# A change to a kernel

A Trainium2 kernel in raw Bass. Each change is traced through the code before it is run; then its result is given, and at the end why.

## The inputs

From the reference program:

~~~python
D_MODEL = 1024
BATCH = 1
SEQ = 256
DEPTH = 2
N_META = 16
D_ATTN = 512
D_REC = 512
D_MIX = D_ATTN + D_REC
ATTN_HEADS = 4
ATTN_HEAD_DIM = 64
V_HEAD_DIM = 2 * ATTN_HEAD_DIM
ROPE_DIM = ATTN_HEAD_DIM // 4
ROPE_THETA = 500000.0
REC_BLOCKS = 8
REC_BLOCK_DIM = D_REC // REC_BLOCKS
CONV_WIDTH = 4
LRU_C = 8.0
D_FF = -(-8 * D_MODEL // (3 * 256)) * 256
Q_BLOCK = 128
EPS = 1e-6
N_IN = 3 * D_ATTN + 2 * D_REC
GRID_W = 64
CTX_LEN = 256
NEG_INF = -1e30
MIX_WIDTH = D_MODEL
A_GROUPS = 4
A_CHUNK = 128
A_WIDTH = MIX_WIDTH // 2
A_GDIM = A_WIDTH // A_GROUPS
B_HEADS = 8
B_WIDTH = MIX_WIDTH - A_WIDTH
B_HDIM = B_WIDTH // B_HEADS
NA_ROWS = 8
NA_COLS = 16
NA_QCB = NA_COLS
NA_KCB = 2 * NA_COLS
C_HEADS = 16
C_KV_HEADS = 4
C_HDIM = D_MODEL // C_HEADS
C_QBLOCK = 128
ROPE_THETA_2 = 10000.0
D_FF_2 = 2816
CONV_W = 3
N_EVEN = (DEPTH + 1) // 2
N_ODD = DEPTH // 2
IN_AB = 2 * A_WIDTH + 3 * B_WIDTH
IN_C = (C_HEADS + 2 * C_KV_HEADS) * C_HDIM
_drawn_inputs = setup_inputs
def setup_inputs(seed=0):
    out = dict(first_inputs(seed))
    for name, value in second_inputs(seed + 1).items():
        if name != "x":
            out[name + "_2"] = value
    return out
def setup_inputs(seed=0):
    import zlib
    import numpy as np
    out = dict(_drawn_inputs(seed))
    spreads = {}
    factors = {'q_norm_g': 5.636,
     'k_norm_g': 4.985,
     'lambda_q2': 4.035,
     'subln_g': 3.866,
     'b_rg': 8.0,
     'b_ig': 8.0,
     'rec_norm_g': 3.589,
     'norm_ffn_g': 3.559,
     'a_b_s_2': 46.448,
     'a_v_g_2': 64.0,
     'b_rpb_2': 64.0,
     'c_q_g_2': 64.0,
     'c_k_g_2': 64.0,
     'conv_b_2': 52.867,
     'ctx_2': 3.201,
     'c_ctx_2': 3.305,
     'b_ada_2': 8.0,
     'norm_g_2': 6.278}
    for name, (base, spread) in spreads.items():
        noise = np.random.default_rng([zlib.crc32(name.encode()), seed]).standard_normal(out[name].shape)
        drawn = base * np.exp(spread * noise) if base else spread * noise
        out[name] = __import__('jax').numpy.asarray(drawn.astype(out[name].dtype))
    for name, factor in factors.items():
        out[name] = (out[name] * factor).astype(out[name].dtype)
    return out
~~~

## The kernel

This version passes the check below. Parts that the changes do not touch are left out, as marked.

~~~python
import math
from contextlib import ExitStack
import numpy as np
import concourse.bass as bass
from concourse import mybir
F32 = mybir.dt.float32
F32R = mybir.dt.float32r
ACT = mybir.ActivationFunctionType
ALU = mybir.AluOpType
AX_X = mybir.AxisListType.X
P = 128
D = 1024
KD = D // P
META = 16
SEQ = 256
CTX = 256
T1 = META + SEQ
T2 = SEQ + CTX
# ... lines 19 to 54 left out
    ident = np.eye(P, dtype=np.float32)
    ones = np.ones((P, P), np.float32)
# ... lines 57 to 60 left out
    both = np.concatenate([ident, ones, bones, spread], 1)
# ... lines 62 to 71 left out
    mirror = np.kron(np.eye(2, dtype=np.float32), np.eye(64, dtype=np.float32)[::-1])
    second = np.concatenate([c2, s2, window, rotation(32, 64, 64), mirror], 1)
    return both, first, second
def parameter_layout():
    at, n = {}, 0
# ... lines 77 to 88 left out
        at[name] = (n, w)
# ... lines 90 to 93 left out
def program(nc, hT, ctxT, params, lamv, wgate, wsb, rpb, c_both, c_first, c_second,
            w_in1, w_out1, w_gu1, w_dn1, w_ada, w_in2, w_out2, w_qkv, w_outc, w_up2, w_dn2, out):
    ctx = ExitStack()
    with ctx:
# ... lines 98 to 100 left out
        def S(name):
            if name not in sems:
                sems[name] = ctx.enter_context(nc.semaphore(name))
            return sems[name]
# ... lines 105 to 111 left out
        Y = sb("Y", 4096)
        tmp = sb("tmp", 5120)
# ... lines 114 to 116 left out
        small = sb("small", 64)
# ... lines 118 to 122 left out
        with nc.sbuf_tensor("big", [P, 2 * FH * 512], F32) as big:
# ... lines 124 to 126 left out
        PA = ctx.enter_context(nc.psum_tensor("PA", [P, 4, 512], F32))
        PB = ctx.enter_context(nc.psum_tensor("PB", [P, 4, 512], F32))
        def tiles(t, start, n, width):
            return t[:, start:start + n * width].rearrange("p (n w) -> p n w", w=width)
        H = tiles(H_t, 0, KD, TH)
        XH, XL = tiles(XH_t, 0, KD, 512), tiles(XL_t, 0, KD, 512)
        XHf = tiles(XH_t.bitcast(F32), 0, KD, 512)
# ... lines 134 to 138 left out
        ident, ones, bones = cboth[:, 0:128], cboth[:, 128:256], cboth[:, 256:384]
# ... lines 140 to 161 left out
        class Linear:
            def __init__(self, kind, src, n, T, rhs, ready, dst=None, tile0=0, kt=KD, ada=None, layer=0):
# ... lines 164 to 179 left out
                self.d0 = take("of_dve", {"add": n * self.outs, "glu": n, "conv": n * self.outs}.get(kind, 0))
                self.h0 = take("hid", n if kind in ("glu", "conv") else 0)
                self.c0 = take("conv", n if kind == "conv" else 0)
                self.next = None
# ... lines 184 to 189 stand in the diff
            def tile(self, i, s, q):
                return self.t0 + self.tps * s + q + 1 + i * (self.step * self.tps)
# ... lines 192 to 194 left out
            def place(self, s, q):
                return (self.u0 + (self.tps * s + q) * self.units) % UNITS * UNIT
# ... lines 197 to 223 left out
        XV = (XH, XL)
# ... lines 225 to 228 left out
        prj2 = tiles(big, 0, 20, 512)
        lins = []
        def linear(*a, **k):
            L = Linear(*a, **k)
            if lins:
                lins[-1].next, L.prev = L, lins[-1]
            lins.append(L)
            return L
        plan = []
# ... lines 238 to 255 left out
            def value(self, name, k):
                return {"n_sq": self.q0 + k + 1, "n_acc": self.a0 + k, "n_pe": self.d0 + k + 1, "n_xn": self.x0 + k + 1,
                        "post": self.p0 + k + 1, "x_ready": self.xr0 + (k + 1) * len(self.groups)}[name]
        def ffn(l, T, kind, w_up, w_dn, dst, ready, ada_up=False, ada_down=False):
            for hf in range(2):
# ... lines 261 to 264 left out
                dn = linear(down_kind, w_dn[l], KD, T, ACTV, lambda k, h0=up.h0: ("hid", h0 + k + 1), dst=dst, kt=FH,
                            tile0=KD * hf, ada=ada_chunks(KD) if ada_down else None)
# ... lines 267 to 273 left out
        def norm(writers, *a, **k):
            n = Norm(*a, alone=not writers, direct=a[0] == "pre" and a[3] is H2, **k)
            for w in writers:
                w.stat = n
            plan.append(("norm", n))
            return n
        writers = []
        for l in range(2):
            n = norm(writers, "pre", l, T1, H1, [(0, T1, ("mixg", l), None)])
            rdy = tiles_ready(n)
            for tile0, n in ((0, 2), (4, 2), (8, 6)):
                a = linear("copy", w_in1[l], n, T1, XV, rdy, dst=prj1, tile0=tile0,
                           ada=ada_chunks(2) if l and tile0 == 0 else None)
# ... lines 287 to 290 left out
            writers = [linear("add", w_out1[l], 2, T1, XV, lambda k, x0=x0: ("x_ready", x0 + (k + 2 if k < 4 else 1)),
                              dst=H1, ada=ada_chunks(2)),
                       linear("add", w_out1[l], 2, T1, XV, all_ready(), dst=H1, tile0=4, ada=ada_chunks(2))]
# ... lines 294 to 300 left out
        for l in range(2):
            both = [(0, SEQ, (l, 0, A_MIX), (0, 0)), (SEQ, T2, (l, 1, A_MIX), (0, 1))]
            T = T2 if l == 0 else SEQ
# ... lines 304 to 321 stand in the diff
            n = norm([n], "pre", l, T, H2, groups)
            w = ffn(l, T, "conv", w_up2, w_dn2, YV, tiles_ready(n), ada_up=l == 0, ada_down=l == 0)
            if l == 0:
                plan.append(("turn", ada_at[0] // 2 - 1))
# ... lines 326 to 384 left out
        window = cphase[:, 512:768].unsqueeze(1)
        rot2 = cphase[:, 768:896]
        mirror = cphase[:, 896:1024]
# ... lines 388 to 398 stand in the diff
            return (prj2[:, 4 * g:4 * g + 4, 0:SEQ], 4) if g < 2 else (prj2[:, 8:10, :], 2)
        def m3_SQ(g):
            return tiles(big, 6144 + g * 1024, m3_group(g)[1], SEQ if g < 2 else T2)
# ... lines 402 to 476 left out
        def _(pe):
# ... lines 478 to 484 left out
            def linear_pe(L):
# ... lines 486 to 491 left out
                def body(i, s):
# ... lines 493 to 506 left out
                    for oo in range(L.outs):
# ... lines 508 to 510 left out
                        if first(i, o, 4):
                            if L.prev and not L.loop:
                                name, value = L.prev.evacuated(L.prev.n * L.prev.outs - 4 + o)
                                pe.wait_ge(S(name), value)
                        else:
# ... lines 516 to 519 left out
                            elif oo == 0:
                                pe.wait_ge(S("of_act"), L.a0 + s - 1 + i * L.step)
                            else:
                                pe.wait_ge(S("of_dve"), L.d0 + s - 1 + i * L.step)
                        for n in range(L.kt):
                            k = L.order[n]
                            if s == 0 and oo == 0:
                                name, value = L.ready(k)
                                pe.wait_ge(S(name), value)
                            c = w + k * P
                            for m, (W, X) in enumerate(((WH_t, hi), (WH_t, lo), (WL_t, hi))):
# ... lines 531 to 536 stand in the diff
            def norm_pe(n):
                if n.direct:
                    if n.r0:
                        pe.wait_ge(S("n_rt"), n.r0)
                    for k in range(KD):
                        pe.wait_ge(S("n_sq"), n.value("n_sq", k))
# ... lines 543 to 576 left out
            def mix1_pe(l):
# ... lines 578 to 613 left out
                def scores(u):
                    if u >= 2:
                        pe.wait_ge(S("at_m"), 9 * l + u - 1)
                    for c in range(2):
                        r = slice(64 * c, 64 * c + 64)
                        ps = PA[:, 2 * (u % 2) + c, :]
                        if u < 8:
                            h, qb = divmod(u, 2)
                            nk = 128 * qb + 128
                            mm = pe.matmul(ps[:, 0:nk], QQ[r, h, 128 * qb:128 * qb + 128], KK[r, h, 0:nk],
                                           start=True, stop=True)
                        else:
                            for h in range(4):
                                mm = pe.matmul(ps[32 * h:32 * h + 32, 0:T1], QQ[r, h, T1 - TAIL:T1], KK[r, h, :],
                                               start=True, stop=True)
                    mm.then_inc(S("at_s"), 1)
                def turn(u):
                    h, qb = divmod(u, 2)
                    pe.wait_ge(S("at_a"), 9 * l + u + 1)
                    if qb == 0 and h >= 2:
                        pe.wait_ge(S("at_ev"), 5 * l + h - 1)
                    for kb in range(qb + 1 if u < 8 else 3):
                        n = min(128, T1 - 128 * kb)
                        mm = pe.transpose(PB[0:n, h % 2, 128 * (qb + kb):128 * (qb + kb) + 128],
                                          m1_A[u % 2][:, 128 * kb:128 * kb + n], ident)
                    mm.then_inc(S("at_T"), 1)
                def values(h):
# ... lines 641 to 643 left out
                    at = m1_AT[h % 2]
# ... lines 645 to 664 left out
                values(4)
                pe.wait_ge(S("o_sq"), l + 1)
                row_sums(PB[:, 0, :], ones[:, 0:32], TB, "o_sum")
# ... lines 668 to 728 stand in the diff
                    for i in range(4):
                        mm = pe.transpose(PA[:, n, i * 128:(i + 1) * 128], prj2[:, 16 + i, n * 128:(n + 1) * 128], ident)
# ... lines 731 to 754 stand in the diff
                        mm = pe.matmul(ps[:, i, 0:SEQ], rotg2[g // 2], m3_group(g)[0][:, i, 0:SEQ], start=True, stop=True)
                    mm.then_inc(S("m3_rot"), 1)
                pe.wait_ge(S("of_act"), before.a0 + before.n * before.outs)
# ... lines 758 to 774 left out
                for g in range(3):
# ... lines 776 to 782 left out
                    for j in range(4):
                        r = slice(32 * j, 32 * j + 32)
                        o = (PB, PA, PB)[g][:, j, 0:SEQ]
                        pe.matmul(o, spread[r, :], m3_RH[g][r, :], start=True, stop=False)
# ... lines 787 to 803 stand in the diff
                if what == "linear":
# ... lines 805 to 817 left out
        def _(dve):
            count = [0]
            def link(ins):
                count[0] += 1
                ins.then_inc(S("dve_chain"), 1)
                dve.wait_ge(S("dve_chain"), count[0])
# ... lines 824 to 836 left out
            def linear_dve(L):
# ... lines 838 to 842 left out
                def body(i, s):
                    todo = L.freed(i, s)
                    def splits(q):
                        for x in todo[q]:
                            split_lo(*x)
                    if L.kind == "add":
                        for q in range(L.outs):
# ... lines 850 to 852 left out
                            dve.tensor_tensor(L.dst[:, k, 0:T], L.dst[:, k, 0:T], PA[:, (L.b0 + o) % 4, 0:T],
                                              ALU.add).then_inc(S("of_dve"), 1)
# ... lines 855 to 860 left out
                            else:
                                splits(q)
                    elif L.kind == "copy":
                        for q in range(L.outs):
# ... lines 865 to 870 stand in the diff
                        dve.wait_ge(S("out_ready"), L.tile(i, s, 1))
                        dve.tensor_tensor(glu_p[s % 2], glu_g[s % 2], PA[:, (L.b0 + 2 * s + 1) % 4, 0:T],
# ... lines 873 to 905 left out
            def norm_dve(n):
# ... lines 907 to 917 left out
                def scale(k):
# ... lines 919 to 921 left out
                    for a, b, gain, _ in n.groups:
                        g = pcol(gain, k) if isinstance(gain[0], str) else modc(*gain, k)
                        ins = dve.scalar_tensor_tensor(xnb[k % 4][:, a:b], n.src[:, k, a:b], g, rt[:, a:b],
                                                       ALU.mult, ALU.mult)
                    ins.then_inc(S("n_xn"), 1)
                def low(k):
                    for g, (a, b, _, shift) in enumerate(n.groups):
                        dve.wait_ge(S("n_hi"), n.h0 + k * len(n.groups) + g + 1)
                        if shift is None:
                            ins = dve.tensor_tensor(XL[:, k, a:b], xnb[k % 4][:, a:b], XHf[:, k, a:b], ALU.subtract)
                        else:
                            ins = dve.scalar_tensor_tensor(XL[:, k, a:b], xnb[k % 4][:, a:b], shiftc(n.l, shift, k),
# ... lines 934 to 1056 left out
            def mix1_dve(l):
# ... lines 1058 to 1076 left out
                def negmax(u):
                    nk = 128 * (u % 2) + 128 if u < 8 else T1
                    dve.wait_ge(S("at_s"), 9 * l + u + 1)
                    for c in range(2):
                        ps, p = PA[:, 2 * (u % 2) + c, 0:nk], m1_P[u % 2][:, c, 0:nk]
                        if u == 8:
                            mask = tail_mask
                        elif u % 2:
                            ps, p = (x.rearrange("p (b k) -> p b k", k=128) for x in (ps, p))
                            mask = cphase[:, M0:M0 + 2 * T1].rearrange("p (b k) -> p b k", k=T1)[:, :, 0:128]
                        else:
                            mask = tri
                        ins = dve.tensor_tensor_reduce(p, ps, mask, -0.125, 3.0e38, ALU.add, ALU.min,
                                                       mn[u % 2][:, c:c + 1])
                    ins.then_inc(S("at_m"), 1)
# ... lines 1092 to 1113 left out
                dve.reciprocal(m1_row[0], m1_row[0]).then_inc(S("o_rc"), 1)
                dve.wait_ge(S("o_rh"), l + 1)
                dve.tensor_tensor(RL[0], m1_row[0], RHf[0], ALU.subtract).then_inc(S("o_row"), 1)
                def o_low(h):
                    dve.wait_ge(S("o_hi"), 4 * l + h + 1)
                    dve.tensor_tensor(XL[:, h, 0:T1], OB[:, h, :], XHf[:, h, 0:T1], ALU.subtract).then_inc(S("x_ready"), 1)
                for h in range(4):
                    dve.wait_ge(S("o_bc"), 4 * l + h + 1)
                    dve.scalar_tensor_tensor(OB[:, h, :], OB[:, h, :], gsub[:, l:l + 1], o_bank(h)[:, 0:T1],
                                             ALU.mult, ALU.mult).then_inc(S("o_n"), 1)
# ... lines 1124 to 1192 stand in the diff
                last.then_inc(S("rotg2"), 1)
                dve.wait_ge(S("of_act"), qkv2.a0 + qkv2.n * qkv2.outs)
# ... lines 1195 to 1202 left out
                for g in range(3):
# ... lines 1204 to 1211 left out
                    dve.reciprocal(m3_row[g], m3_row[g]).then_inc(S("m3_rc"), 1)
# ... lines 1213 to 1216 left out
                for g in range(3):
                    dve.wait_ge(S("m3_bc"), g + 1)
# ... lines 1219 to 1225 stand in the diff
                elif what == "norm":
                    norm_dve(x)
# ... lines 1228 to 1238 left out
        def _(act):
            count = [0]
            def link(ins):
                count[0] += 1
                ins.then_inc(S("act_chain"), 1)
                act.wait_ge(S("act_chain"), count[0])
# ... lines 1245 to 1253 left out
            def square(n, k, src):
# ... lines 1255 to 1261 left out
                if k == 0:
                    if n.index:
                        act.wait_ge(S("n_sum"), n.index)
                    dst = acc
                else:
                    if k >= 3:
                        act.wait_ge(S("n_acc"), n.value("n_acc", k - 2))
                    dst = sqb[k % 2]
                act.activation(dst[:, 0:n.T], src, ACT.Square).then_inc(S("n_sq"), 1)
            def linear_act(L):
# ... lines 1272 to 1274 left out
                def body(i, s):
# ... lines 1276 to 1278 left out
                    def splits(q):
                        for x in todo[q]:
                            split_hi(*x)
                    if L.ada is not None:
# ... lines 1283 to 1285 left out
                        if half == 1:
# ... lines 1287 to 1290 left out
                            act.activation(ada_rows, PB[:, 1, 0:256], ACT.Copy).then_inc(S("ada_row"), 1)
                    if L.kind in ("copy", "add"):
                        for q in range(L.outs):
                            done(q)
                            if L.kind == "copy":
                                o = L.outs * s + q
                                k = (0 if L.kt == FH else L.tile0) + o + i * (L.outs * st)
# ... lines 1298 to 1303 stand in the diff
                                if not last:
                                    splits(q)
                                act.wait_ge(S("of_dve"), L.d0 + L.outs * s + q + 1)
# ... lines 1307 to 1318 left out
                    elif L.kind == "conv":
                        if not first(i, s, 2) or L.tile0:
                            act.wait_ge(S("hid"), L.h0 + s - 1 + i * st)
                        for x in range(2):
# ... lines 1323 to 1325 left out
                            act.activation(conv[s % 2][x][:, 0:T], PA[:, (L.b0 + o) % 4, 0:T], ACT.Identity,
                                           bias=biasv(L.layer)[:, bass.ds(c, 1)],
                                           scale=tapv(L.layer, 1)[:, bass.ds(c, 1)]).then_inc(S("conv_mid"), 1)
# ... lines 1329 to 1431 left out
            def mix1_act(l, before):
# ... lines 1433 to 1449 left out
                def exps(u):
                    nk = 128 * (u % 2) + 128 if u < 8 else T1
                    act.wait_ge(S("at_m"), 9 * l + u + 1)
                    for c in range(2):
                        p = m1_P[u % 2][:, c, 0:nk]
                        ins = act.activation(p, p, ACT.Exp, bias=mn[u % 2][:, c:c + 1], scale=-1.0,
                                             accum_out=rs[u % 2][:, c:c + 1])
                    ins.then_inc(S("at_e"), 1)
                def evac_T(h):
                    act.wait_ge(S("at_T"), 9 * l + min(2 * h + 2, 9))
                    if h >= 2:
                        act.wait_ge(S("at_o"), 5 * l + h - 1)
                    if h < 4:
                        ins = act.activation(m1_AT[h % 2], PB[:, h % 2, 0:384], ACT.Copy)
                    else:
                        act.activation(m1_AT[0][:, 0:256], PB[:, 0, 0:256], ACT.Copy)
                        ins = act.activation(m1_AT[0][0:T1 - 256, 256:384], PB[0:T1 - 256, 0, 256:384], ACT.Copy)
                    ins.then_inc(S("at_ev"), 1)
# ... lines 1468 to 1489 left out
                act.activation(TB, OB, ACT.Square).then_inc(S("o_sq"), 1)
                act.wait_ge(S("o_sum"), l + 1)
                act.activation(m1_row[0], PB[:, 0, 0:T1], ACT.Sqrt, bias=eps, scale=1.0 / 128).then_inc(S("o_rt"), 1)
                act.wait_ge(S("o_rc"), l + 1)
                act.activation(RH[0], m1_row[0], ACT.Copy).then_inc(S("o_rh"), 1)
# ... lines 1495 to 1557 stand in the diff
                    act.activation(m3_SQ(g), m3_group(g)[0], ACT.Square).then_inc(S("m3_sq"), 1)
                for n in range(2):
                    act.wait_ge(S("v3_T"), n + 1)
                    act.activation(m3_V[:, 2 * n:2 * n + 2, :], PB[:, 2 + n, :].rearrange("p (n c) -> p n c", c=256),
                                   ACT.Copy).then_inc(S("v3_ev"), 1)
                for g in range(3):
                    act.wait_ge(S("m3_sum"), max(g + 1, 2))
                    act.activation(m3_row[g], m3_sums[g], ACT.Sqrt, bias=eps, scale=1.0 / 64).then_inc(S("m3_rt"), 1)
                for g in range(3):
# ... lines 1567 to 1573 stand in the diff
                    linear_act(x)
                    before = x
                elif what == "norm":
# ... lines 1577 to 1588 left out
        def _(pool):
# ... lines 1590 to 1593 left out
            for r in range(4):
                for h in range(8):
                    q2, half = r // 2, r % 2
                    src = bass.AP(rpb.tensor, h * 465 + (7 - r) * 31 + 15 - 63, [[1, 64], [31, 4], [1, 64]])
                    dst = Y[half * 64:half * 64 + 64, (h * 2 + q2) * 256:(h * 2 + q2 + 1) * 256]
# ... lines 1599 to 1648 left out
    both, first_c, second_c = constant_columns()
# ... lines 1650 to 1664 left out
        "w_in2": tiles_of(i["w_in_ab_2"][0], 0, KD, 2),
# ... lines 1666 to 1681 left out
~~~

## The check

Each version is built for the chip and then run in the instruction-level simulator with its race detector on. The run must end, and the outputs must be finite and agree with the reference within bounds. A version can fail by a data race, a semaphore race, a deadlock, NaN or inf, wrong values, a read of memory that it has not written, or a refusal by the build. The simulator fills memory that was never written with NaN and refuses most reads of bytes that still belong to an earlier tile.

## Change 1, to the kernel above

~~~diff
--- before.py
+++ after.py
@@ -184,6 +184,7 @@
                 self.after = None
                 self.stat = None
                 self.lru = None
+                self.gmlp = False
                 self.order = list(range(kt))
             def chunk(self, s, q):
                 return self.raw0 + self.mul * s, q
@@ -304,18 +305,21 @@
             n = norm(writers, "pre", l, T2, H2, both)
             rdy = tiles_ready(n)
             if l == 0:
-                plan.append(("linear", linear("copy", w_in2, 10, T2, XV, rdy, dst=prj2)))
+                plan.append(("linear", linear("copy", w_in2, 4, T2, XV, rdy, dst=prj2)))
+                rest = linear("copy", w_in2, 6, T2, XV, rdy, dst=prj2, tile0=8)
+                rest.gmlp = True
+                plan.append(("linear", rest))
                 plan.append(("mix2", 0))
-                mixed = lambda k: ("g_ready", k + 1) if k < 4 else ("a_low", 4 * (k - 3))
+                mixed = lambda k: ("g_ready", k + 1) if k < 4 else ("a_low", 2 * (k - 3))
             else:
                 plan.append(("linear", linear("copy", w_qkv, 4, SEQ, XV, rdy, dst=prj2)))
                 plan.append(("linear", linear("copy", w_qkv, 2, T2, XV, rdy, dst=prj2, tile0=8)))
                 plan.append(("mix3", 0))
-                mixed = lambda k: ("a_low", 16 + 2 * (k + 1))
+                mixed = lambda k: ("a_low", 8 + k + 1)
             w = linear("copy", w_out2 if l == 0 else w_outc, 4, T, XV, mixed, dst=YV,
                        ada=ada_chunks(4) if l == 0 else None)
             plan.append(("linear", w))
-            w.after = ("a_low", 16)
+            w.after = ("a_low", 8)
             groups = [(0, SEQ, (l, 0, G_MIX), None), (SEQ, T2, (l, 1, G_MIX), None)][:T // SEQ]
             n = norm([w], "post", l, T, YV, groups)
             groups = [(0, SEQ, (l, 0, A_FFN), (24, 0)), (SEQ, T2, (l, 1, A_FFN), (24, 1))][:T // SEQ]
@@ -388,11 +392,13 @@
         wsT = tiles(cphase, 1024, 4, 128)
         bsb = cphase[:, 1024 + 512:1024 + 1024]
         a_V = tiles(tmp, 0, 4, 512)
-        a_P = [tmp[:, 2048:2560], tmp[:, 2560:3072], big[:, 10240:10752]]
-        a_PT = [tiles(tmp, 3072 + j * 1024, 4, 256) for j in range(2)]
-        a_m, a_s, a_r = ([small[:, c + j:c + j + 1] for j in range(3)] for c in (21, 25, 29))
+        a_P = [[tmp[:, 2048 + (2 * j + c) * 512:2048 + (2 * j + c + 1) * 512] for c in range(2)] for j in range(3)]
+        def a_PT(second, j):
+            at = ((8192, 0), (8192, 6144))[second][j]
+            return [tiles(big, at + c * 1024, 4, 256) for c in range(2)]
+        a_m, a_s, a_r = ([small[:, c + 2 * j:c + 2 * j + 2] for j in range(3)] for c in (21, 27, 40))
         g_mu = g_rt = big[:, 10752:11264]
-        g_sq, g_V = prj2[:, 16:20, :], tiles(big, 8192, 4, 512)
+        g_sq, g_V = tiles(tmp, 0, 4, 512), tiles(tmp, 2048, 4, 512)
         m3_V = tiles(tmp, 0, 4, 256)
         rotg2 = [cphase[:, 1024 + g * P:1024 + (g + 1) * P] for g in range(2)]
         def m3_group(g):
@@ -531,6 +537,8 @@
                                 mm = pe.matmul(PA[:, (L.b0 + o) % 4, 0:T], W[:, c:c + P], X[:, k, 0:T],
                                                start=(n == 0 and m == 0), stop=(n == L.kt - 1 and m == 2))
                         mm.then_inc(S("out_ready"), 1)
+                        if L.gmlp:
+                            gmlp_pe(o)
                     if L.lru:
                         lru_pe(L.lru[0], L.lru[1] + s)
                 repeat(pe, L.n, L.step, body, L.loop)
@@ -668,61 +676,62 @@
                 pe.wait_ge(S("o_row"), l + 1)
                 for h in range(4):
                     spread_rows(o_bank(h), 0, h).then_inc(S("o_bc"), 1)
-            def attend_pe(T0, U, scores, keys, value, place, beside):
-                def turn(u):
-                    pe.wait_ge(S("a_p"), T0 + u + 1)
-                    if u >= 2:
-                        pe.wait_ge(S("a_ev"), T0 + u - 1)
-                    for kb in range(len(keys(u))):
-                        mm = pe.transpose(PA[:, 2 + u % 2, kb * 128:(kb + 1) * 128],
-                                          a_P[u % 3][:, kb * 128:(kb + 1) * 128], ident)
-                    mm.then_inc(S("a_T"), 1)
+            def attend_pe(second, n, scores, keys, value):
+                P0 = 16 * second
+                def turn(p):
+                    for c in range(2):
+                        pe.wait_ge(S("a_p"), 2 * (P0 + p) + c + 1)
+                        if P0 + p:
+                            pe.wait_ge(S("a_ev"), 2 * (P0 + p) + c - 1)
+                        for kb in range(len(keys(p))):
+                            mm = pe.transpose(PB[:, 2 + c, kb * 128:(kb + 1) * 128],
+                                              a_P[p % 3][c][:, kb * 128:(kb + 1) * 128], ident)
+                        mm.then_inc(S("a_T"), 1)
                 def values(v):
-                    pe.wait_ge(S("a_ev"), T0 + 2 * v + 2)
+                    pe.wait_ge(S("a_ev"), 2 * P0 + 4 * v + 4)
                     if v >= 2:
-                        pe.wait_ge(S("a_low"), T0 // 2 + v - 1)
-                    row = place(v)[1]
+                        pe.wait_ge(S("a_low"), P0 // 2 + v - 1)
                     blocks = keys(2 * v)
                     for j, kb in enumerate(blocks):
-                        mm = pe.matmul(PB[row:row + 64, v % 2, 0:256], value(v, kb), a_PT[v % 2][:, j, :],
-                                       start=(j == 0), stop=(j == len(blocks) - 1))
+                        for c in range(2):
+                            mm = pe.matmul(PB[64 * c:64 * c + 64, v % 2, 0:256], value(v, c, kb),
+                                           a_PT(second, v % 2)[c][:, j, :],
+                                           start=(j == 0), stop=(j == len(blocks) - 1))
                     mm.then_inc(S("a_o"), 1)
-                for t in range(U + 3):
-                    if t < U:
+                for t in range(n + 4):
+                    if t < n:
                         scores(t)
-                    if 2 <= t < U + 2:
+                    if 2 <= t < n + 2:
                         turn(t - 2)
                     if t >= 4 and t % 2 == 0:
                         values((t - 4) // 2)
-                    beside(t)
-            def gmlp_pe(t):
-                if t == 1:
+                values(n // 2 - 1)
+            def gmlp_pe(o):
+                if o == 1:
                     pe.wait_ge(S("g_v"), 1)
                     for i in range(4):
                         mm = pe.matmul(PB[:, 2, :], ones, prj2[:, 4 + i, :], start=(i == 0), stop=(i == 3))
                     mm.then_inc(S("g_sum"), 1)
-                elif 5 <= t < 9:
-                    i = t - 5
-                    pe.wait_ge(S("g_sq"), i + 1)
-                    pe.matmul(PB[:, 3, :], ones, g_sq[:, i, :], start=(i == 0), stop=(i == 3)).then_inc(S("g_sum"), 1)
-                elif 17 <= t < 21:
-                    n = t - 17
+                elif o == 2:
+                    for i in range(4):
+                        pe.wait_ge(S("g_sq"), i + 1)
+                        mm = pe.matmul(PB[:, 3, :], ones, g_sq[:, i, :], start=(i == 0), stop=(i == 3))
+                    mm.then_inc(S("g_sum"), 1)
+                elif o == 4:
                     pe.wait_ge(S("g_n"), 4)
-                    if n >= 2:
-                        pe.wait_ge(S("g_ev"), n - 1)
+                    for n in range(4):
+                        for g in range(4):
+                            mm = pe.transpose(PB[:, n, g * 128:(g + 1) * 128],
+                                              prj2[:, 4 + g, n * 128:(n + 1) * 128], ident)
+                        mm.then_inc(S("g_T"), 1)
+                elif o == 5:
+                    pe.wait_ge(S("csecond_loaded"), 32)
+                    pe.wait_ge(S("g_ev"), 4)
                     for g in range(4):
-                        mm = pe.transpose(PB[:, 2 + n % 2, g * 128:(g + 1) * 128],
-                                          prj2[:, 4 + g, n * 128:(n + 1) * 128], ident)
-                    mm.then_inc(S("g_T"), 1)
-                elif 22 <= t < 26:
-                    g = t - 22
-                    pe.wait_ge(S("g_ev"), 4)
-                    if g >= 2:
-                        pe.wait_ge(S("g_b"), g - 1)
-                    for n in range(4):
-                        mm = pe.matmul(PB[:, 2 + g % 2, n * 128:(n + 1) * 128], g_V[:, n, g * 128:(g + 1) * 128],
-                                       wsT[:, g, :], start=True, stop=True)
-                    mm.then_inc(S("g_m"), 1)
+                        for n in range(4):
+                            mm = pe.matmul(PB[:, g, n * 128:(n + 1) * 128], g_V[:, n, g * 128:(g + 1) * 128],
+                                           wsT[:, g, :], start=True, stop=True)
+                        mm.then_inc(S("g_m"), 1)
             def mix2_pe(before):
                 pe.wait_ge(S("of_act"), before.a0 + before.n * before.outs)
                 for n in range(4):
@@ -731,24 +740,28 @@
                     mm.then_inc(S("v2_T"), 1)
                 pe.wait_ge(S("v2_ev"), 4)
                 pe.wait_ge(S("q2_ready"), 1)
-                pe.wait_ge(S("csecond_loaded"), 32)
                 pe.wait_ge(S("bias_ready"), 1)
-                def keys(u):
-                    return range(4) if u % 4 < 2 else range(2, 4)
-                def scores(u):
-                    h, b = divmod(u, 4)
-                    if u >= 2:
-                        pe.wait_ge(S("a2_e"), u - 1)
-                    r = slice(64 * (h % 2), 64 * (h % 2) + 64)
-                    k0 = 128 * keys(u)[0]
-                    mm = pe.matmul(PA[:, u % 2, 0:512 - k0], prj2[r, 8 + h // 2, b * 128:(b + 1) * 128],
-                                   prj2[r, 12 + h // 2, k0:512], start=True, stop=True)
+                pe.wait_ge(S("g_y"), 4)
+                def keys(p):
+                    return range(4) if p % 4 < 2 else range(2, 4)
+                def scores(p):
+                    i, b = divmod(p, 4)
+                    if p >= 2:
+                        pe.wait_ge(S("a2_e"), 2 * p - 2)
+                    k0 = 128 * keys(p)[0]
+                    for c in range(2):
+                        r = slice(64 * c, 64 * c + 64)
+                        mm = pe.matmul(PA[:, 2 * (p % 2) + c, 0:512 - k0], prj2[r, 8 + i, b * 128:(b + 1) * 128],
+                                       prj2[r, 12 + i, k0:512], start=True, stop=True)
                     if b < 2:
-                        mm = pe.matmul(PA[:, u % 2, 0:SEQ], mirror, Y[:, (2 * h + b) * 256:(2 * h + b + 1) * 256],
-                                       start=False, stop=True, skip_group_check=True)
+                        for c in range(2):
+                            h = 2 * i + c
+                            mm = pe.matmul(PA[:, 2 * (p % 2) + c, 0:SEQ], mirror,
+                                           Y[:, (2 * h + b) * 256:(2 * h + b + 1) * 256],
+                                           start=False, stop=True, skip_group_check=True)
                     mm.then_inc(S("a2_s"), 1)
-                attend_pe(0, 32, scores, keys, lambda v, kb: a_V[:, kb, (v // 2) * 64:(v // 2) * 64 + 64],
-                          lambda v: (0, (v // 2) % 2 * 64, 0), gmlp_pe)
+                attend_pe(0, 16, scores, keys,
+                          lambda v, c, kb: a_V[:, kb, (v // 2 * 2 + c) * 64:(v // 2 * 2 + c) * 64 + 64])
             def mix3_pe(before):
                 def rotate(g, ps):
                     for i in range(m3_group(g)[1]):
@@ -787,17 +800,19 @@
                         mm = pe.matmul(o, spread[r, :], m3_RL[g][r, :], start=False, stop=True)
                     mm.then_inc(S("m3_bc"), 1)
                 pe.wait_ge(S("m3_ready"), 3)
-                def scores(u):
-                    j, c, b = u // 4, u // 2 % 2, u % 2
-                    if u >= 2:
-                        pe.wait_ge(S("a3_e"), u - 1)
-                    r = slice(64 * c, 64 * c + 64)
-                    pe.matmul(PA[:, u % 2, :], prj2[r, j, b * 128:(b + 1) * 128], prj2[r, 8 + j // 4, :],
-                              start=True, stop=True).then_inc(S("a3_s"), 1)
-                def value(v, kb):
-                    g = (v // 2) // 4 * 2 + v % 2
+                def scores(p):
+                    j, b = divmod(p, 2)
+                    if p >= 2:
+                        pe.wait_ge(S("a3_e"), 2 * p - 2)
+                    for c in range(2):
+                        r = slice(64 * c, 64 * c + 64)
+                        mm = pe.matmul(PA[:, 2 * (p % 2) + c, :], prj2[r, j, b * 128:(b + 1) * 128],
+                                       prj2[r, 8 + j // 4, :], start=True, stop=True)
+                    mm.then_inc(S("a3_s"), 1)
+                def value(v, c, kb):
+                    g = v // 4 * 2 + c
                     return m3_V[:, kb, g * 64:(g + 1) * 64]
-                attend_pe(32, 32, scores, lambda u: range(4), value, lambda v: (0, v % 2 * 64, 0), lambda t: None)
+                attend_pe(1, 16, scores, lambda p: range(4), value)
             pe.wait_ge(S("cboth_loaded"), 16)
             before = None
             for what, x in plan:
@@ -865,6 +880,8 @@
                             if L.stat:
                                 accumulate(L.stat, L.outs * s + q)
                             splits(q)
+                            if L.gmlp:
+                                gmlp_dve(L.outs * s + q)
                     elif L.kind == "glu":
                         splits(0)
                         dve.wait_ge(S("of_act"), L.a0 + s + 1 + i * st)
@@ -1124,69 +1141,71 @@
                     if h:
                         o_low(h - 1)
                 o_low(3)
-            def gmlp_dve(t):
+            def gmlp_dve(o):
                 VA, UU = prj2[:, 4:8, :], prj2[:, 0:4, :]
-                if t == 2:
+                if o == 1:
                     dve.wait_ge(S("g_sum"), 1)
                     link(dve.tensor_scalar(g_mu, PB[:, 2, :], 1.0 / 512, None, ALU.mult))
-                if 2 <= t < 6:
-                    dve.tensor_tensor(VA[:, t - 2, :], VA[:, t - 2, :], g_mu, ALU.subtract).then_inc(S("g_vc"), 1)
-                elif 10 <= t < 14:
+                    for i in range(4):
+                        dve.tensor_tensor(VA[:, i, :], VA[:, i, :], g_mu, ALU.subtract).then_inc(S("g_vc"), 1)
+                elif o == 2:
                     dve.wait_ge(S("g_rt"), 1)
-                    c = slice((t - 10) * 128, (t - 9) * 128)
-                    dve.reciprocal(g_rt[:, c], g_rt[:, c]).then_inc(S("g_rc"), 1)
-                elif t in (14, 15):
-                    dve.wait_ge(S("g_rc"), 4)
-                    for i in (2 * t - 28, 2 * t - 27):
+                    link(dve.reciprocal(g_rt, g_rt))
+                    for i in range(4):
                         dve.scalar_tensor_tensor(VA[:, i, :], VA[:, i, :], pcol("avg", i), g_rt, ALU.mult,
                                                  ALU.mult).then_inc(S("g_n"), 1)
-                if 23 <= t < 27:
-                    g = t - 23
-                    dve.wait_ge(S("g_m"), g + 1)
+                elif o == 5:
+                    dve.wait_ge(S("csecond_loaded"), 32)
                     dve.wait_ge(S("g_u"), 1)
-                    b = bsb[:, g * 128:(g + 1) * 128].unsqueeze(1).to_broadcast([P, 4, 128])
-                    dve.tensor_tensor(VA[:, g, :].rearrange("p (n t) -> p n t", t=128),
-                                      PB[:, 2 + g % 2, :].rearrange("p (n t) -> p n t", t=128), b,
-                                      ALU.add).then_inc(S("g_b"), 1)
-                    dve.wait_ge(S("g_b"), g + 1)
-                    dve.tensor_tensor(VA[:, g, :], VA[:, g, :], UU[:, g, :], ALU.mult).then_inc(S("g_y"), 1)
-                if 25 <= t < 29:
-                    g = t - 25
-                    dve.wait_ge(S("g_hi"), g + 1)
-                    dve.tensor_tensor(XL[:, g, :], VA[:, g, :], XHf[:, g, :], ALU.subtract).then_inc(S("g_ready"), 1)
+                    for g in range(4):
+                        dve.wait_ge(S("g_m"), g + 1)
+                        b = bsb[:, g * 128:(g + 1) * 128].unsqueeze(1).to_broadcast([P, 4, 128])
+                        dve.tensor_tensor(VA[:, g, :].rearrange("p (n t) -> p n t", t=128),
+                                          PB[:, g, :].rearrange("p (n t) -> p n t", t=128), b,
+                                          ALU.add).then_inc(S("g_b"), 1)
+                    for g in range(4):
+                        dve.wait_ge(S("g_b"), g + 1)
+                        dve.tensor_tensor(VA[:, g, :], VA[:, g, :], UU[:, g, :], ALU.mult).then_inc(S("g_y"), 1)
             def mix2_dve():
-                dve.wait_ge(S("csecond_loaded"), 32)
                 dve.wait_ge(S("rpb_loaded"), 16 * 32)
                 dve.tensor_tensor(tiles(Y, 0, 16, 256), tiles(Y, 0, 16, 256),
                                   window.to_broadcast([P, 16, 256]), ALU.add).then_inc(S("bias_ready"), 1)
-                attend("a2", 0, 32, lambda u: 512 if u % 4 < 2 else 256,
-                       lambda v: (v // 2 // 2 + 4, (v // 2) % 2 * 64, (v % 2) * 256), gmlp_dve)
-            def attend(name, T0, U, width, place, beside):
-                def negmax(u):
-                    dve.wait_ge(S(name + "_s"), u + 1)
-                    if u >= 3:
-                        dve.wait_ge(S(name + "_e"), u - 2)
-                    dve.tensor_reduce(a_m[u % 3], PA[:, u % 2, 0:width(u)], AX_X, ALU.max,
-                                      negate=True).then_inc(S(name + "_m"), 1)
-                def norm(u):
-                    dve.wait_ge(S(name + "_e"), u + 1)
-                    w = width(u)
-                    link(dve.reciprocal(a_r[u % 3], a_s[u % 3]))
-                    dve.tensor_scalar(a_P[u % 3][:, 0:w], a_P[u % 3][:, 0:w], a_r[u % 3], None,
-                                      ALU.mult).then_inc(S("a_p"), 1)
+                def gmlp_low(t):
+                    if 2 <= t < 6:
+                        g = t - 2
+                        dve.wait_ge(S("g_hi"), g + 1)
+                        dve.tensor_tensor(XL[:, g, :], prj2[:, 4 + g, :], XHf[:, g, :],
+                                          ALU.subtract).then_inc(S("g_ready"), 1)
+                attend("a2", 0, 16, lambda p: 512 if p % 4 < 2 else 256, lambda v: (v // 2 + 4, v % 2 * 256), gmlp_low)
+            def attend(name, P0, n, width, place, beside):
+                def negmax(p):
+                    dve.wait_ge(S(name + "_s"), p + 1)
+                    for c in range(2):
+                        if p >= 3:
+                            dve.wait_ge(S(name + "_e"), 2 * p + c - 5)
+                        dve.tensor_reduce(a_m[p % 3][:, c:c + 1], PA[:, 2 * (p % 2) + c, 0:width(p)], AX_X, ALU.max,
+                                          negate=True).then_inc(S(name + "_m"), 1)
+                def norm(p):
+                    dve.wait_ge(S(name + "_e"), 2 * p + 2)
+                    w = width(p)
+                    link(dve.reciprocal(a_r[p % 3], a_s[p % 3]))
+                    for c in range(2):
+                        dve.tensor_scalar(a_P[p % 3][c][:, 0:w], a_P[p % 3][c][:, 0:w], a_r[p % 3][:, c:c + 1], None,
+                                          ALU.mult).then_inc(S("a_p"), 1)
                 def lowv(v):
-                    k, row, col = place(v)
-                    dve.wait_ge(S("a_hi"), T0 // 2 + v + 1)
-                    dve.tensor_tensor(XL[row:row + 64, k, col:col + 256], PB[row:row + 64, v % 2, 0:256],
-                                      XHf[row:row + 64, k, col:col + 256], ALU.subtract).then_inc(S("a_low"), 1)
-                for t in range(U + 4):
-                    if t < U:
+                    k, col = place(v)
+                    dve.wait_ge(S("a_hi"), P0 // 2 + v + 1)
+                    dve.tensor_tensor(XL[:, k, col:col + 256], PB[:, v % 2, 0:256],
+                                      XHf[:, k, col:col + 256], ALU.subtract).then_inc(S("a_low"), 1)
+                for t in range(n + 4):
+                    if t < n:
                         negmax(t)
-                    if 1 <= t <= U:
+                    if 1 <= t <= n:
                         norm(t - 1)
                     if t >= 5 and t % 2 == 1:
                         lowv((t - 5) // 2)
                     beside(t)
+                lowv(n // 2 - 1)
             def mix3_dve():
                 for g, gain in enumerate((cqg8, pcol("ckg"))):
                     last = dve.tensor_scalar(rotg2[g], rot2, gain, None, ALU.mult)
@@ -1219,7 +1238,7 @@
                     dst = m3_group(g)[0] if g < 2 else tiles(big, 8 * 512, 4, SEQ)
                     dve.tensor_tensor(dst, tiles(tmp, 1024 + g * 1024, 4, SEQ), (PB, PA, PB)[g][:, :, 0:SEQ],
                                       ALU.mult).then_inc(S("m3_ready"), 1)
-                attend("a3", 32, 32, lambda u: 512, lambda v: (v // 2, v % 2 * 64, 0), lambda t: None)
+                attend("a3", 16, 16, lambda p: 512, lambda v: (v, 0), lambda t: None)
             for what, x in plan:
                 if what == "linear":
                     linear_dve(x)
@@ -1298,6 +1317,10 @@
                                 if L.stat:
                                     square(L.stat, k, PA[:, (L.b0 + o) % 4, 0:T])
                                 act.activation(L.dst[:, k, 0:T], PA[:, (L.b0 + o) % 4, 0:T], ACT.Copy).then_inc(S("of_act"), 1)
+                                if L.gmlp:
+                                    splits(q)
+                                    gmlp_act(o, L)
+                                    continue
                             elif L.stat:
                                 k = (0 if L.kt == FH else L.tile0) + L.outs * s + q
                                 last = k == KD - 1
@@ -1495,63 +1518,69 @@
                 for h in range(4):
                     act.wait_ge(S("o_n"), 4 * l + h + 1)
                     act.activation(XH[:, h, 0:T1], OB[:, h, :], ACT.Copy).then_inc(S("o_hi"), 1)
-            def attend_act(name, T0, U, place, kbs, beside):
-                def exps(u):
-                    act.wait_ge(S(name + "_m"), u + 1)
-                    if u >= 3:
-                        act.wait_ge(S("a_T"), T0 + u - 2)
-                    w = kbs(u) * 128
-                    act.activation(a_P[u % 3][:, 0:w], PA[:, u % 2, 0:w], ACT.Exp, bias=a_m[u % 3],
-                                   accum_out=a_s[u % 3]).then_inc(S(name + "_e"), 1)
-                def evac_T(u):
-                    v = u // 2
-                    act.wait_ge(S("a_T"), T0 + u + 1)
-                    if v >= 2:
-                        act.wait_ge(S("a_o"), T0 // 2 + v - 1)
-                    n = kbs(u)
-                    act.activation(a_PT[v % 2][:, 0:n, (u % 2) * 128:(u % 2) * 128 + 128],
-                                   PA[:, 2 + u % 2, 0:n * 128].rearrange("p (n t) -> p n t", t=128),
-                                   ACT.Copy).then_inc(S("a_ev"), 1)
+            def attend_act(name, P0, n, place, kbs, beside):
+                def exps(p):
+                    w = kbs(p) * 128
+                    for c in range(2):
+                        act.wait_ge(S(name + "_m"), 2 * p + c + 1)
+                        if p >= 3:
+                            act.wait_ge(S("a_T"), 2 * (P0 + p) + c - 5)
+                        act.activation(a_P[p % 3][c][:, 0:w], PA[:, 2 * (p % 2) + c, 0:w], ACT.Exp,
+                                       bias=a_m[p % 3][:, c:c + 1],
+                                       accum_out=a_s[p % 3][:, c:c + 1]).then_inc(S(name + "_e"), 1)
+                def evac_T(p):
+                    v = p // 2
+                    for c in range(2):
+                        act.wait_ge(S("a_T"), 2 * (P0 + p) + c + 1)
+                        if v >= 2:
+                            act.wait_ge(S("a_o"), P0 // 2 + v - 1)
+                        m = kbs(p)
+                        act.activation(a_PT(P0 // 16, v % 2)[c][:, 0:m, (p % 2) * 128:(p % 2) * 128 + 128],
+                                       PB[:, 2 + c, 0:m * 128].rearrange("p (n t) -> p n t", t=128),
+                                       ACT.Copy).then_inc(S("a_ev"), 1)
                 def high(v):
-                    k, row, col = place(v)
-                    act.wait_ge(S("a_o"), T0 // 2 + v + 1)
-                    act.activation(XH[row:row + 64, k, col:col + 256], PB[row:row + 64, v % 2, 0:256],
-                                   ACT.Copy).then_inc(S("a_hi"), 1)
-                for t in range(U + 4):
-                    if t < U:
+                    k, col = place(v)
+                    act.wait_ge(S("a_o"), P0 // 2 + v + 1)
+                    act.activation(XH[:, k, col:col + 256], PB[:, v % 2, 0:256], ACT.Copy).then_inc(S("a_hi"), 1)
+                for t in range(n + 4):
+                    if t < n:
                         exps(t)
-                    if 2 <= t < U + 2:
+                    if 2 <= t < n + 2:
                         evac_T(t - 2)
-                    if t >= 4 and t % 2 == 0:
-                        high((t - 4) // 2)
+                    if t >= 5 and t % 2 == 1:
+                        high((t - 5) // 2)
                     beside(t)
-            def gmlp_act(t):
-                if 4 <= t < 8:
-                    i = t - 4
-                    act.wait_ge(S("g_vc"), i + 1)
-                    act.activation(g_sq[:, i, :], prj2[:, 4 + i, :], ACT.Square).then_inc(S("g_sq"), 1)
-                elif t == 9:
-                    act.wait_ge(S("g_sum"), 5)
+                high(n // 2 - 1)
+            def gmlp_act(o, L):
+                VA, UU = prj2[:, 4:8, :], prj2[:, 0:4, :]
+                if o == 0:
+                    act.wait_ge(S("of_act"), L.a0)
+                    act.activation(VA, VA, ACT.Gelu_apprx_tanh).then_inc(S("g_v"), 1)
+                    act.activation(UU, UU, ACT.Gelu_apprx_tanh).then_inc(S("g_u"), 1)
+                elif o == 1:
+                    for i in range(4):
+                        act.wait_ge(S("g_vc"), i + 1)
+                        act.activation(g_sq[:, i, :], prj2[:, 4 + i, :], ACT.Square).then_inc(S("g_sq"), 1)
+                elif o == 2:
+                    act.wait_ge(S("g_sum"), 2)
                     act.activation(g_rt, PB[:, 3, :], ACT.Sqrt, bias=eps, scale=1.0 / 512).then_inc(S("g_rt"), 1)
-                elif 18 <= t < 22:
-                    n = t - 18
-                    act.wait_ge(S("g_T"), n + 1)
-                    act.activation(g_V[:, n, :], PB[:, 2 + n % 2, :], ACT.Copy).then_inc(S("g_ev"), 1)
-                elif 24 <= t < 28:
-                    g = t - 24
-                    act.wait_ge(S("g_y"), g + 1)
-                    act.activation(XH[:, g, :], prj2[:, 4 + g, :], ACT.Copy).then_inc(S("g_hi"), 1)
+                elif o == 4:
+                    for n in range(4):
+                        act.wait_ge(S("g_T"), n + 1)
+                        act.activation(g_V[:, n, :], PB[:, n, :], ACT.Copy).then_inc(S("g_ev"), 1)
+                elif o == 8:
+                    act.wait_ge(S("of_act"), L.a0 + 4)
+                    act.activation(prj2[:, 8:12, :], prj2[:, 8:12, :], ACT.Copy, scale=0.125).then_inc(S("q2_ready"), 1)
             def mix2_act(before):
                 act.wait_ge(S("of_act"), before.a0 + before.n * before.outs)
-                VA, UU = prj2[:, 4:8, :], prj2[:, 0:4, :]
-                act.activation(prj2[:, 8:12, :], prj2[:, 8:12, :], ACT.Copy, scale=0.125).then_inc(S("q2_ready"), 1)
                 for n in range(4):
                     act.wait_ge(S("v2_T"), n + 1)
                     act.activation(a_V[:, n, :], PA[:, n, :], ACT.Copy).then_inc(S("v2_ev"), 1)
-                act.activation(VA, VA, ACT.Gelu_apprx_tanh).then_inc(S("g_v"), 1)
-                act.activation(UU, UU, ACT.Gelu_apprx_tanh).then_inc(S("g_u"), 1)
-                attend_act("a2", 0, 32, lambda v: (v // 2 // 2 + 4, (v // 2) % 2 * 64, (v % 2) * 256),
-                           lambda u: 4 if u % 4 < 2 else 2, gmlp_act)
+                def gmlp_high(t):
+                    if t < 4:
+                        act.wait_ge(S("g_y"), t + 1)
+                        act.activation(XH[:, t, :], prj2[:, 4 + t, :], ACT.Copy).then_inc(S("g_hi"), 1)
+                attend_act("a2", 0, 16, lambda v: (v // 2 + 4, v % 2 * 256), lambda p: 4 if p % 4 < 2 else 2, gmlp_high)
             def mix3_act(before):
                 act.wait_ge(S("of_act"), before.a0 + before.n * before.outs)
                 for g in range(3):
@@ -1567,7 +1596,7 @@
                     act.wait_ge(S("m3_rc"), g + 1)
                     act.activation(m3_RH[g], m3_row[g], ACT.Copy).then_inc(S("m3_rh"), 1)
                 act.wait_ge(S("m3_ready"), 3)
-                attend_act("a3", 32, 32, lambda v: (v // 2, v % 2 * 64, 0), lambda u: 4, lambda t: None)
+                attend_act("a3", 16, 16, lambda v: (v, 0), lambda p: 4, lambda t: None)
             before = None
             for idx, (what, x) in enumerate(plan):
                 if what == "linear":
~~~

### Trace

1. Hunks in order.
 - Linear gets `gmlp = False`.
 - The layer-0 input projection becomes 4+6 steps (8+12 tiles); the second linear, `rest`, is flagged. `a_low` targets are halved.
 - `a_P` becomes 3x2 slots in `tmp` 2048..5120. `a_PT` moves into `big`. The `a_m/a_s/a_r` columns are paired. `g_sq` and `g_V` move to `tmp`.
 - `linear_pe`, `linear_dve` and `linear_act` call `gmlp_*` per tile; these use PB, `prj2` 0..7 and the `g_*` semaphores.
 - `attend_pe`, `attend` and `attend_act` process head pairs: scores in PA 2*(p%2)+c, transposes in PB 2+c, values in PB v%2, 16 units and 8 values per call.
 - `mix2_*` and `mix3_*` call these with P0 0 and 16.

2. Storage. `tmp` holds 5120 columns; the last `a_P` slot ends at 2048+6*512=5120. `big` 8192..10240 is `prj2` 16..19, and 0..2048 is `prj2` 0..3. Does `a_PT(0,1)` destroy UU before DVE multiplies by it? The first write is `evac_T(2)` at t=4 on ACT. `gmlp_high` at t=3 has already waited `g_y` 4 there, after all multiplies. `prj2` 16..19 is read by the v2_T transposes, ahead of any a_T increment on PE. Other users of `small` columns are left out.

3. GMLP front, o=0 to 2. ACT at o=0 waits `of_act` L.a0, so tiles 0..7 are stored, then raises `g_v` and `g_u`. PE at o=1 waits `g_v`, sums into PB 2 and raises `g_sum` to 1. DVE forms `g_mu` under `link` and subtracts (`g_vc` 1..4). ACT squares, PE sums into PB 3 and `g_sum` becomes 2. The square root overwrites the bytes of `g_mu`, but ACT has waited `g_vc` 4, so those reads are over. PE at o=1 waits only on ACT's o=0 work, so no cycle shows there.

4. GMLP back, o=4, 5 and 8. PE waits `g_n` 4 and transposes into PB 0..3; ACT copies to `g_V` (`g_ev` 1..4). PE waits `g_ev` 4 before reusing those banks. DVE waits `g_m`, `g_u` and `csecond_loaded`, then `g_b` before each multiply. ACT at o=8 waits L.a0+4, exactly tiles 8..11, and scales them. Whether `repeat` unrolls this linear, and when the `csecond` DMA is issued, stand in lines left out.

5. Moving to mix2. `a_V` overwrites `g_sq`; PE's `g_sq` reads ended at `g_sum` 2, which ACT waited for. `a_P` overwrites `g_V`; the first exponential follows `a2_s`, and PE completes matmuls in program order after the `g_V` readers. PB 2 and 3 are free because PE waits `g_y` 4.

6. Scores. For p=2 the wait is `a2_e` 2, both halves of p=0; for p=15 it is 28, through p=13. Each c has its own bank, so `start=True` for c=1 does not clear c=0's bits before the mirror matmul accumulates. For p=3, b=3, k0=256 and width 256: consistent with `kbs` 2.

7. Turns. `turn(1)`, c=0 waits `a_ev` 1, the eviction of (0,0); `turn(15)`, c=1 waits 30, that of (14,1). Values: v=0 waits `a_ev` 4, v=7 waits 32. Do the interleaved c groups in one bank clear each other? The Trainium skill's PSUM page says `first_mm` clears only the quadrants written; rows 0..63 and 64..127 are different quadrants, and each group owns its own.

8. How many times does `values` run? PE loops `for t in range(n + 4)` with n=16, so t=0..19. `if t >= 4 and t % 2 == 0` holds at t=4,6,...,18, giving v=0,1,...,7. All 8 are issued inside the loop. Then `values(n // 2 - 1)` outside it issues v=7 again. The earlier code also covered all of its 16 values inside the loop (t=4..34) and had no trailing call.

9. Do DVE and ACT absorb the repeat? DVE: odd t=5..19 gives `lowv` 0..7, then `lowv(7)` again. ACT: odd t=5..19 gives `high` 0..7, then `high(7)` again. Each of `a_o`, `a_hi` and `a_low` therefore receives 9 increments per attend call, while every target assumes 8.

10. What orders the second `values(7)`? Its waits are `a_ev` 32, already met by the first, and `a_low` P0//2+v-1 = 6, which is `lowv(5)`, also already met by the first. So PE proceeds at once to rewrite PB[:, 1, 0:256], starting with `start=True`. Meanwhile the first `values(7)` raised `a_o` to 8, and `high(7)` waits only `a_o` 8 before reading PB[:, 1, 0:256]; `lowv(7)` reads it after `a_hi` 8. Nothing makes PE wait for `a_hi` 8 or `a_low` 8, and nothing makes ACT wait for `a_o` 9. A TensorE write and a ScalarE read of the same bank and quadrants are unordered. The skill's PSUM page says the hardware does not arbitrate this and raises a collision, with colliding reads returning wrong data.

11. Same pattern on SBUF: the second `high(7)` waits only `a_o` 8 and rewrites XH[:, 7, 256:512], while DVE's `lowv(7)` may be reading `XHf` there and PE, released at `a_low` 8, may be reading XH in the output projection. The second `lowv(7)` likewise rewrites XL after `a_low` 8 has released PE.

12. Later effects. In mix3, P0//2=8 but the counters already stand at 9, so `high(0)`'s wait for `a_o` 9 is satisfied by the surplus increment before its own `values(0)`. That wait then no longer orders the read of PB bank 0, later in the run. No wait becomes unreachable, since the counts run over rather than short; a hang does not follow from this.

13. Weighing. The GMLP move, the scores and the transposes close on their waits. The first fault met is the duplicate `values(7)` at the end of mix2, racing with `high(7)` and `lowv(7)` on PB bank 1; it is unordered on every schedule. Wrong values would be a later consequence. The forecast is a data race.

Verdict before the run: it fails with a data race (chance of passing: 4 in 100).

### Result

The version failed with a data race.

~~~text
PsumBankConflict: PSUM bank conflict (core 0): Activation READ(PB) and the earlier PE WRITE(PB) both use PSUM bank 5, partitions 0-31, and nothing orders them: the earlier instruction is PE instruction #5803 and engine Activation is only synchronized with PE instructions through #5802.
Prior Instruction I-5713 :  PE Matmult wait:S[a_low]>=6 out=[dt.float32@PB_set+512:[[2048, 64], [1, 256]]] in=[dt.float32@big_set:[[11264, 128], [1, 256]], dt.float32@tmp_set+1408:[[5120, 128], [1, 64]]] start_tensor_calc=True stop_tensor_calc=False tile_size=(128, 64) tile_position=(0, 0) 
Current Instruction I-14472 : ACT Activation wait:S[a_o]>=8 out=[dt.float32r@XH_t_set+3840:[[4096, 128], [1, 256]]] in=[dt.float32@PB_set+512:[[2048, 128], [1, 256]], 0, 1, 0] func=ActivationFunctionType.Copy  update:S[a_hi]++1
~~~

## Trying a fix

Steps 8 to 10 found it. PE #5803, waiting `a_low` 6, is the first matmul of the second `values(7)`, on PB bank 1 (PSUM bank 5). `high(7)` waits only `a_o` 8, ordering PE through #5802. The trailing `values`, `high` and `lowv` calls must all go.

~~~diff
--- before.py
+++ after.py
@@ -706,5 +706,4 @@
                     if t >= 4 and t % 2 == 0:
                         values((t - 4) // 2)
-                values(n // 2 - 1)
             def gmlp_pe(o):
                 if o == 1:
@@ -1206,5 +1205,4 @@
                         lowv((t - 5) // 2)
                     beside(t)
-                lowv(n // 2 - 1)
             def mix3_dve():
                 for g, gain in enumerate((cqg8, pcol("ckg"))):
@@ -1551,5 +1549,4 @@
                         high((t - 5) // 2)
                     beside(t)
-                high(n // 2 - 1)
             def gmlp_act(o, L):
                 VA, UU = prj2[:, 4:8, :], prj2[:, 0:4, :]
~~~

Each engine's loop runs t to 19 and issues v=0 to 7 once. `a_o`, `a_hi` and `a_low` then end at 8 after mix2 and 16 after mix3, which are the targets of `mixed` and the base P0//2=8. No wait needs a ninth increment. The run had reached the end of mix2 with no earlier report, so much of the remaining risk of a race lies in mix3: the new `a_PT` places in `big` and the wider `a_P` in `tmp`, beside lines left out. A pass is likely. Chance of passing: 88 in 100.

The patched version passed the check.

The pass confirms that the three deletions close the race in the simulator; the patched version was not run on a chip. They cure the fault: the duplicate work is gone, no wait is added, and the paired units and the GMLP move stay. No run tested the `lowv` and `high` hunks alone. The forecast's "No wait needs a ninth increment" holds per call only: in mix3 `high(0)` waits `a_o` 9, which its own `values(0)` supplies.

## Why change 1 failed

The Trainium skill's PSUM page gives the rule: a TensorE write and a ScalarE or VectorE access of one bank and quadrant need ordering. Before the change each `values(v)` ran once, and from v = 2 on it waited for the `lowv(v - 2)` that last read its bank; a repeated v asks for no newer `lowv`. By that page a chip would be harmed too wherever the two accesses overlap in time, with a collision error and wrong reads (not run).

The trace in hindsight. The forecast of a data race was right, by the right cause. Step 8 decided it by counting the calls inside the loop, and step 10 named the pair that the message prints.

The further faults of step 11 and the surplus of step 12 follow from the code but were not seen in a run; the patched version has neither. Its pass also settles, for the simulator only, step 2's `small` columns and step 4's doubt over `repeat` and `csecond`, which rested on left-out lines, and the forecast's doubt over `a_PT` and `a_P` in mix3.

To carry over. When a pipelined loop is rewritten with a new trip count and a drain call after it, count the calls made inside the loop and check that the drain is not a repeat whose waits are already met.
